# A change to a kernel

A Trainium2 kernel in raw Bass. Each change is traced through the code before it is run; then its result is given, and at the end why.

## The inputs

From the reference program:

~~~python
D_MODEL = 1024
BATCH = 1
SEQ = 512
DEPTH = 1
CHUNK = 64
HEAD_DIM = 64
D_MIX = D_MODEL
LRU_WIDTH = D_MIX // 2
LRU_BLOCKS = LRU_WIDTH // HEAD_DIM
LRU_BLOCK_DIM = LRU_WIDTH // LRU_BLOCKS
CONV_WIDTH = 4
LRU_C = 8.0
SWA_HEADS = D_MIX // 4 // HEAD_DIM
SWA_KV_HEADS = max(SWA_HEADS // 2, 1)
SWA_GROUP = SWA_HEADS // SWA_KV_HEADS
SWA_WIDTH = SWA_HEADS * HEAD_DIM
WINDOW = 128
SWA_NW = WINDOW // CHUNK
SB_HEADS = D_MIX // 4 // HEAD_DIM
SB_WIDTH = SB_HEADS * HEAD_DIM
SB_BLOCK = 128
SPLIT_SIZES = (LRU_WIDTH, LRU_WIDTH, SWA_WIDTH, SWA_KV_HEADS * HEAD_DIM, SWA_KV_HEADS * HEAD_DIM, SB_WIDTH, SB_WIDTH, SB_WIDTH)
PROJ_WIDTH = sum(SPLIT_SIZES)
NUM_BUCKETS = 32
MAX_DISTANCE = 128
N_EXPERTS = 32
TOP_K = 4
D_EXPERT = D_MODEL
SWIGLU_ALPHA = 1.702
SWIGLU_LIMIT = 7.0
MOE_BLOCK = 256
DN_ALPHA = (2 * DEPTH) ** 0.25
DN_BETA = (8 * DEPTH) ** -0.25
LN_EPS = 1e-5
RMS_EPS = 1e-6
kernel_name = 'hybrid_lru_swa_stickbreak_moe_deepnorm'
def setup_inputs(seed: int = 0) -> dict:
    key = jax.random.key(seed)
    k = jax.random.split(key, 32)
    L, D = DEPTH, D_MODEL
    def nrm(i, shape, scale):
        return scale * jax.random.normal(k[i], shape, jnp.float32)
    u = jax.random.uniform(k[31], (L, LRU_WIDTH), jnp.float32, 0.9, 0.999)
    a0 = u ** (1.0 / LRU_C)
    lru_lambda = jnp.log(a0) - jnp.log1p(-a0)
    return {
        'x': nrm(0, (BATCH, SEQ, D), 1.0),
        'ln_in_g': 1.0 + nrm(1, (D,), 0.02),
        'ln_in_b': nrm(2, (D,), 0.02),
        'rel_bias': nrm(3, (NUM_BUCKETS, SWA_HEADS), 0.5),
        'w_in': nrm(4, (L, D, PROJ_WIDTH), D ** -0.5),
        'b_in': nrm(5, (L, PROJ_WIDTH), 0.01),
        'conv_w': nrm(6, (L, CONV_WIDTH, LRU_WIDTH), CONV_WIDTH ** -0.5),
        'conv_b': nrm(7, (L, LRU_WIDTH), 0.01),
        'w_rg_a': nrm(8, (L, LRU_BLOCKS, LRU_BLOCK_DIM, LRU_BLOCK_DIM), LRU_BLOCK_DIM ** -0.5),
        'b_rg_a': nrm(9, (L, LRU_WIDTH), 0.01),
        'w_rg_x': nrm(10, (L, LRU_BLOCKS, LRU_BLOCK_DIM, LRU_BLOCK_DIM), LRU_BLOCK_DIM ** -0.5),
        'b_rg_x': nrm(11, (L, LRU_WIDTH), 0.01),
        'lru_lambda': lru_lambda,
        'sinks': nrm(12, (L, SWA_HEADS), 0.5),
        'grp_gain': 1.0 + nrm(13, (L, D_MIX), 0.02),
        'w_out': nrm(14, (L, D_MIX, D), DN_BETA * D_MIX ** -0.5),
        'b_out': nrm(15, (L, D), 0.01),
        'ln1_g': 1.0 + nrm(16, (L, D), 0.02),
        'ln1_b': nrm(17, (L, D), 0.02),
        'w_router': nrm(18, (L, D, N_EXPERTS), D ** -0.5),
        'b_router': nrm(19, (L, N_EXPERTS), 0.01),
        'w_exp_in': nrm(20, (L, N_EXPERTS, D, 2 * D_EXPERT), D ** -0.5),
        'b_exp_in': nrm(21, (L, N_EXPERTS, 2 * D_EXPERT), 0.01),
        'w_exp_out': nrm(22, (L, N_EXPERTS, D_EXPERT, D), DN_BETA * D_EXPERT ** -0.5),
        'b_exp_out': nrm(23, (L, N_EXPERTS, D), 0.01),
        'ln2_g': 1.0 + nrm(24, (L, D), 0.02),
        'ln2_b': nrm(25, (L, D), 0.02),
    }
def setup_inputs(seed=0):
    import zlib
    import numpy as np
    out = dict(_drawn_inputs(seed))
    spreads = {}
    factors = {'b_rg_a': 24.066,
     'b_rg_x': 8.0,
     'sinks': 7.746,
     'grp_gain': 3.163,
     'b_out': 3.976,
     'b_router': 3.049,
     'b_exp_in': 8.0,
     'b_exp_out': 8.0,
     'ln2_g': 8.094,
     'ln2_b': 7.99}
    for name, (base, spread) in spreads.items():
        noise = np.random.default_rng([zlib.crc32(name.encode()), seed]).standard_normal(out[name].shape)
        drawn = base * np.exp(spread * noise) if base else spread * noise
        out[name] = jnp.asarray(drawn.astype(out[name].dtype))
    for name, factor in factors.items():
        out[name] = (out[name] * factor).astype(out[name].dtype)
    return out
~~~

## The kernel

This version passes the check below. Parts that the changes do not touch are left out, as marked.

~~~python
import math
from contextlib import ExitStack
import concourse.bass as bass
import numpy as np
from concourse import mybir
F32 = mybir.dt.float32
F32R = mybir.dt.float32r
BF16 = mybir.dt.bfloat16
I32 = mybir.dt.int32
ALU = mybir.AluOpType
ACT = mybir.ActivationFunctionType
AX = mybir.AxisListType
P = 128
SEQ = 512
D = 1024
NT = SEQ // P
KD = D // P
LRU_TILES = 4
CHUNK = 64
NCH = SEQ // CHUNK
BKT = 32
NREL = 192
E = 32
# ... lines 24 to 40 left out
RAW = 12
PARTS = 4
CW = 2048
MIX_CHUNKS = 13
IN_CHUNKS = KD
# ... lines 46 to 54 left out
WIN_ORDER = [0, 1, 6, 7, 8, 4, 5, 2, 3]
IN_JOBS = [("x0", "x1"), ("x2", "x3"), ("bq0", "bq1"), ("bk0", "bk1"), ("bv0", "bv1"), ("sq0", "sq1"),
           ("sk", "sv"), ("g0", "g1"), ("g2", "g3")]
MIX_RAW = 4
C_ID = 0
# ... lines 60 to 68 left out
C_EPS = C_NEG_DUMP + 1
NCONST = C_EPS + 1
V_BIN = 0
# ... lines 72 to 77 left out
V_SINK = V_GAIN + 8
V_LNG = V_SINK + 2
# ... lines 80 to 84 left out
def t5_buckets():
    rel = np.arange(NREL) - (P - 1)
# ... lines 87 to 114 left out
GROUPS = [(512, (0, 1, 2, 3)), (256, (4, 5)), (256, (6, 7))]
NORM_ORDER = [0, 1, 2]
IN_ORDER_K = [k for g in NORM_ORDER for k in GROUPS[g][1]]
def normed_by(g):
    return sum(len(GROUPS[n][1]) for n in NORM_ORDER[:NORM_ORDER.index(g) + 1])
def sum_bank(i):
# ... lines 121 to 138 stand in the diff
    ctx = ExitStack()
    with ctx:
        def sem(name):
            return ctx.enter_context(nc.semaphore(name))
        def sb(name, shape, dt=F32, where=ctx):
            return where.enter_context(nc.sbuf_tensor(name, shape, dt))
# ... lines 145 to 156 stand in the diff
        gate_parts = sb("gate_parts", [P, NT, 3, E + 1], BF16)
        count = sb("count", [P, E])
        extra = sb("extra", [P, E])
        e_one = sb("e_one", [P, E])
        reach = sb("reach", [P, E])
        ov_int = sb("ov_int", [P, OVER + 1], I32)
# ... lines 163 to 166 left out
        ident = cst[:, C_ID:C_ID + P]
# ... lines 168 to 171 left out
        hi0 = sb("hi0", [P, CW], F32R, first_parts)
        lo0 = sb("lo0", [P, CW], F32R, first_parts)
        x0_hi = sb("x0_hi", [P, KD, SLOTS], F32R, first_parts)
        x0_lo = sb("x0_lo", [P, KD, SLOTS], F32R, first_parts)
        hi1 = sb("hi1", [P, CW], F32R, first_parts)
        first_parts.close()
# ... lines 178 to 196 stand in the diff
        band0 = mb("band0", [P, 2, P])
        tmp = mb("tmp", [P, SEQ])
# ... lines 199 to 222 left out
        top = mb("top", [P, NT, 8])
# ... lines 224 to 255 left out
        t_a, t_x = (raw[:, s, :].rearrange("p (c s) -> p c s", c=LRU_TILES) for s in (MIX_RAW, MIX_RAW + 1))
        rms = [kdup[:, 0, 0:SEQ], kdup[:, 1, 0:SEQ], tmp[:, :]]
        squares = [conv_in[:, c, 0:SEQ] for c in range(4)]
        squares += [vshift[:, 2 * c:2 * c + 2, :, :].rearrange("p a b c -> p (a b c)") for c in range(2)]
        squares += [sbk[:, c, :] for c in range(2)]
        scaled = [sbq[:, 2 * i:2 * i + 2, :].rearrange("p a s -> p (a s)") for i in range(2)]
# ... lines 262 to 280 stand in the diff
        sp_exp = sem("sp_exp")
        job_ready, job_copied = sem("job_ready"), sem("job_copied")
# ... lines 283 to 307 left out
        def wide(v):
            return bass.AP(tensor=v.tensor, offset=v.offset, ap=[[0, P], [1, D]])
        w_in, w_out = t["w_in"], t["w_out"]
        def mixer_chunk(g):
            if g < 9:
                src, c = w_in, WIN_ORDER[g]
            else:
                src, c = w_out, g % MIX_RAW
# ... lines 316 to 318 left out
        def ring_slot(c0):
            return (c0 + MIX_RAW) % RAW
        def raw_full(turn, c0):
            return 16 * (c0 // RAW + 1) + 16 * (EXP_CHUNKS // RAW) * turn
# ... lines 323 to 328 stand in the diff
                for i in range(NT):
                    sp.dma_start(x[:, i, :], t["x"][P * i:P * i + P, :]).then_inc(x_in[i], 16)
# ... lines 331 to 349 stand in the diff
                sp.wait_ge(lru_out, LRU_TILES)
                for s in range(MIX_RAW, MIX_RAW + 2):
                    ahead(s)
                sp.wait_ge(yn_ready, KD)
                for s in range(MIX_RAW + 2, RAW):
# ... lines 355 to 368 left out
                sp.dma_start(acc_dram[SEQ:SEQ + P, :], scaled_pad).then_inc(acc_out, 16)
# ... lines 370 to 373 left out
            def _(act):
                act.dma_start(vec[:, :], t["channel_params"]).then_inc(param_in, 16)
# ... lines 376 to 378 left out
                def normalise(i):
                    act.wait_ge(off0_ready, i + 1)
                    act.activation(x[:, i, :], x[:, i, :], ACT.Identity, scale=rstd[:, i:i + 1],
                                   bias=off0[:, i:i + 1]).then_inc(xn_ready, 1)
# ... lines 383 to 386 left out
                        normalise(i - 1)
                normalise(NT - 1)
# ... lines 389 to 395 stand in the diff
                act.wait_ge(zeroed, 1)
                def job(name):
                    n = JOB[name]
                    bank = psum[:, n % 4, :]
                    act.wait_ge(job_ready, n + 1)
                    kind, c = name[:-1], int(name[-1]) if name[-1].isdigit() else 0
                    if kind == "bq":
                        for b in range(2):
                            r = slice(64 * b, 64 * b + 64)
                            last = act.activation(sbq[r, 2 * c + b, :], bank[r, :], ACT.Identity, scale=0.125,
                                                  bias=q8[r, 2 + c:3 + c])
                    elif kind == "bk":
# ... lines 408 to 417 stand in the diff
                            last = act.activation(qbd[r, c, :, 64 * b:64 * b + 64],
                                                  bank[r, :].rearrange("p (c q) -> p c q", c=NCH), ACT.Identity,
                                                  scale=0.125, bias=q8[r, c:c + 1])
                    elif name == "sk":
                        for j in range(2):
                            r = slice(64 * j, 64 * j + 64)
# ... lines 424 to 429 stand in the diff
                    elif kind == "x":
                        last = act.activation(conv_in[:, c, 3:3 + SEQ], bank, ACT.Identity,
                                              bias=vec[:, V_BIN + c:V_BIN + c + 1])
                    elif kind == "g":
                        last = act.activation(y[:, c, :], bank, ACT.Gelu_apprx_tanh,
                                              bias=vec[:, V_BIN + 4 + c:V_BIN + 5 + c])
# ... lines 436 to 438 left out
                    elif kind == "q":
                        last = act.activation(rms[c], bank, ACT.Sqrt, scale=1.0 / GROUPS[c][0],
                                              bias=cst[:, C_EPS:C_EPS + 1])
                    elif kind == "v":
                        j = c // 2
                        for b in range(2):
                            r = slice(64 * b, 64 * b + 64)
                            src = bank[r, :].rearrange("p (c b q) -> p c b q", b=2, q=CHUNK)
# ... lines 447 to 449 left out
                    else:
                        dst = (t_a if c % 2 == 0 else t_x)[:, c // 2, :]
                        last = act.activation(dst, bank, ACT.Tanh, scale=0.5, bias=half_b[:, c:c + 1])
                    last.then_inc(job_copied, 1)
                def load_biases(h):
                    for m in range(3):
                        act.dma_start(bsrc[E * m:E * m + E, :], t["b_exp_in"][:, F * h:F * h + F]).then_inc(bsrc_in, 16)
                for what, n in STEPS:
# ... lines 458 to 467 stand in the diff
                        act.dma_start(rel_dram, rel_sb[:, None, :].broadcast_to([4, CHUNK, NREL])).then_inc(rel_out, 16)
                    elif what == "z":
# ... lines 470 to 485 left out
                        act.activation(lg, lg, ACT.Ln, bias=1.0).then_inc(z_logs, 1)
# ... lines 487 to 489 left out
                    elif what == "a" and n % 2:
                        act.wait_ge(av_ready, n // 2 + 1)
                        act.activation(y[:, 6 + n // 2, :], psum[:, 7, :], ACT.Copy).then_inc(av_copied, 1)
                    elif what == "lru" and n == 0:
                        act.wait_ge(rel_out, 16)
                        for h in range(4):
                            src = bass.AP(tensor=rel_dram.tensor, offset=CHUNK * NREL * h + CHUNK - 1,
                                          ap=[[NREL - 1, CHUNK], [1, P]])
                            act.dma_start(band[CHUNK * (h % 2):CHUNK * (h % 2) + CHUNK, h // 2, :], src).then_inc(band_in, 16)
                        for c in range(LRU_TILES):
                            if c == 0:
                                act.drain()
                                act.wait_ge(conv_ready, LRU_TILES)
                                act.wait_ge(job_ready, JOB["r7"] + 1)
                            act.activation(conv_in[:, c, 0:SEQ], t_a[:, c, :], ACT.Tanh, scale=pos_hs[:, c:c + 1],
                                           bias=pos_hs[:, c:c + 1])
                            act.drain()
                            act.activation(t_a[:, c, :], t_a[:, c, :], ACT.Exp, scale=neg_hs[:, c:c + 1],
                                           bias=neg_hs[:, c:c + 1]).then_inc(lru_exp, 1)
                    elif what == "lru" and n == 1:
                        for c in range(LRU_TILES):
                            act.wait_ge(lru_om, c + 1)
                            act.activation(conv_in[:, c, 0:SEQ], conv_in[:, c, 0:SEQ], ACT.Sqrt,
                                           scale=0.25).then_inc(lru_sqrt, 1)
                    elif what == "window":
# ... lines 515 to 518 left out
                        for j in range(2):
                            last = act.activation(esink[:, 8 * j:8 * j + 8], nmx[:, 8 * j:8 * j + 8], ACT.Exp,
                                                  bias=vec[:, V_SINK + j:V_SINK + j + 1])
                        last.then_inc(win_exp, 1)
                        load_biases(0)
                    elif what == "squares":
                        act.drain()
                        for c in GROUPS[n][1]:
                            if n == 0:
                                act.wait_ge(lru_out, c + 1)
                            act.activation(squares[c], y[:, c, :], ACT.Square).then_inc(y_sq, 1)
                act.wait_ge(bsrc_free, 1)
                load_biases(1)
                act.dma_start(gain_b, wide(t["ln1_g"])).then_inc(ln1_in, 16)
                act.dma_start(shift_b, wide(t["ln1_b"])).then_inc(ln1_in, 16)
                for i in range(NT + 1):
# ... lines 535 to 537 left out
                    if i == NT:
                        act.wait_ge(out_ready, 2 * NT)
                        act.wait_ge(raw_in[ring_slot(0)], 16)
                        act.activation(hi0[:, :], raw[:, ring_slot(0), :], ACT.Copy).then_inc(hi_done, 1)
                    if i:
                        act.wait_ge(h1T_ready, i)
                        act.activation(h1T[:, :, P * (i - 1):P * i],
                                       psum[:, 4:6, :].rearrange("p a (k s) -> p (a k) s", k=4),
                                       ACT.Copy).then_inc(h1T_copied, 1)
# ... lines 547 to 552 left out
                act.activation(hi1[:, :], raw[:, ring_slot(1), :], ACT.Copy).then_inc(hi_done, 1)
                act.wait_ge(x0_half_ready, 1)
                act.activation(x0_hi[:, 0:4, :], psum[:, 6, :].rearrange("p (b s) -> p b s", s=SLOTS),
                               ACT.Copy).then_inc(x0_half_hi, 1)
            @block.gpsimd
            def _(pool):
# ... lines 559 to 561 left out
                pool.memset(vpad[:, :, :, :], 0.0)
                pool.memset(conv_in[:, :, 0:3], 0.0)
# ... lines 564 to 594 stand in the diff
                        for k in range(m, 3):
                            rows = slice(E * k, E * k + E)
                            pool.drain()
                            pool.tensor_tensor(bsrc[rows, :], bsrc[rows, :], parts[rows, :], ALU.subtract)
# ... lines 599 to 619 left out
            def _(dve):
# ... lines 621 to 635 left out
                        offset(i - 1)
                offset(NT - 1)
# ... lines 638 to 644 stand in the diff
                dve.drain()
                dve.tensor_tensor(sp_a[:, :], sp_b[:, :], lam, ALU.max).then_inc(small_ready, 1)
                dve.tensor_scalar(sp_d[:, :], lam, -1.0, 0.0, ALU.mult, ALU.max)
                dve.tensor_scalar(q8[:, 0:2], vec[:, V_BIN + 8:V_BIN + 10], 0.125, None, ALU.mult)
                dve.tensor_scalar(q8[:, 2:4], vec[:, V_BIN + 12:V_BIN + 14], 0.125, None, ALU.mult)
# ... lines 650 to 673 left out
                def group_norm(g):
                    dve.wait_ge(job_copied, JOB[f"q{g}"] + 1)
# ... lines 676 to 680 left out
                for what, n in STEPS:
# ... lines 682 to 696 left out
                    elif what == "s":
# ... lines 698 to 700 left out
                        dve.tensor_tensor(z2, z2, psum[:, 5:7, 0:384], ALU.subtract).then_inc(sums_used, 1)
# ... lines 702 to 704 left out
                                dve.tensor_tensor_scan(xc[:, c, :], t_a[:, c, :], t_x[:, c, :], 0.0, ALU.mult, ALU.add)
                    elif (what, n) == ("job", "sk"):
# ... lines 707 to 714 stand in the diff
                        c = int(n[1])
                        dve.wait_ge(job_copied, JOB[n] + 1)
                        dve.tensor_scalar(xc[:, c, :], conv_in[:, c, 0:SEQ], vec[:, V_CONVW + c:V_CONVW + c + 1],
                                          vec[:, V_CONVB + c:V_CONVB + c + 1], ALU.mult, ALU.add)
# ... lines 719 to 724 left out
                    elif what == "window":
# ... lines 726 to 729 left out
                        dve.wait_ge(job_copied, JOB["w3"] + 1)
# ... lines 731 to 742 left out
                    elif what == "weights":
                        dve.wait_ge(win_exp, 1)
                        dve.tensor_tensor(psums[:, :], psums[:, :], esink[:, :], ALU.add)
                        dve.drain()
                        dve.reciprocal(psums[:, :], psums[:, :])
# ... lines 748 to 754 stand in the diff
                            dve.scalar_tensor_tensor(t_x[:, c, :], t_x[:, c, :], 1.0, xc[:, c, :], ALU.add, ALU.mult)
                            dve.drain()
                            dve.scalar_tensor_tensor(conv_in[:, c, 0:SEQ], tmp[:, :], 1.0, conv_in[:, c, 0:SEQ],
                                                     ALU.add, ALU.mult).then_inc(lru_om, 1)
                            dve.drain()
                    elif what == "lru" and n == 1:
                        for c in range(LRU_TILES):
                            dve.wait_ge(lru_sqrt, c + 1)
                            dve.tensor_tensor(t_x[:, c, :], t_x[:, c, :], conv_in[:, c, 0:SEQ], ALU.mult)
                    elif what == "lru" and n == 2:
                        dve.wait_ge(job_copied, JOB["g3"] + 1)
                        for c in range(LRU_TILES):
# ... lines 767 to 774 stand in the diff
                for i in range(NT):
                    for n in range(2):
# ... lines 777 to 792 left out
                    dve.tensor_tensor(x[:, i, :], x[:, i, :], shift_b, ALU.add).then_inc(h1_ready, 1)
# ... lines 794 to 804 left out
                dve.tensor_tensor(lo0[:, :], raw[:, ring_slot(0), :], hi0[:, :].bitcast(F32),
                                  ALU.subtract).then_inc(lo_done, 1)
# ... lines 807 to 814 left out
                dve.tensor_tensor(left[:, :, :], logit, top[:, :, 0:1].broadcast_to([P, NT, E]),
                                  ALU.subtract).then_inc(top_ready, 1)
# ... lines 817 to 871 left out
                dve.tensor_tensor(x0_lo[:, 0:4, :], psum[:, 6, :].rearrange("p (b s) -> p b s", s=SLOTS),
                                  x0_hi[:, 0:4, :].bitcast(F32), ALU.subtract).then_inc(x0_half_lo, 1)
            @block.tensor
            def _(pe):
                pe.wait_ge(cst_in, 16)
                for i in range(NT):
                    pe.wait_ge(xn_ready, i + 1)
                    for k in range(KD):
# ... lines 880 to 886 stand in the diff
                    if n >= 4:
                        pe.wait_ge(job_copied, n - 3)
                    if name[0] == "r":
# ... lines 890 to 892 left out
                        pe.matmul(bank, wrg[:, c // 2, c % 2, :], xc[:, c // 2, :], start=True,
                                  stop=True).then_inc(job_ready, 1)
                        return
                    if name[0] == "w":
# ... lines 897 to 901 left out
                        last.then_inc(job_ready, 1)
                        return
                    if name[0] == "q":
                        g = int(name[1])
                        tiles = GROUPS[g][1]
                        pe.wait_ge(y_sq, normed_by(g))
                        for c in tiles:
# ... lines 909 to 914 stand in the diff
                            last = pe.transpose(bank[:, P * i:P * i + P], prob[:, 4 * int(name[1]) + i, :], ident)
                        last.then_inc(job_ready, 1)
                        return
                    if name[0] == "v":
                        pe.wait_ge(vshift_ready, 1)
                        pe.wait_ge(job_copied, JOB[f"t{name[1]}"] + 1)
                        for i in range(4):
# ... lines 922 to 924 left out
                            last = pe.matmul(bank[:, P * i:P * i + P], v, prob[:, m, :], start=True, stop=True)
                        last.then_inc(job_ready, 1)
                        return
# ... lines 928 to 947 stand in the diff
                    pe.wait_ge(job_copied, JOB["bk1"] + 1)
                    if h:
# ... lines 950 to 956 left out
                def suffix_sums(h):
# ... lines 958 to 966 left out
                    pe.wait_ge(later_ready, h + 1)
                    pe.matmul(at(0, 2, 2), ones, later[:, 0:2, :].rearrange("p a s -> p (a s)"), start=False, stop=True)
# ... lines 969 to 975 stand in the diff
                        last = pe.matmul(psum[:, 7, P * b:SEQ], vpad[:, b, h, :], z[:, KOFF[b]:KOFF[b] + KEYS[b]],
                                         start=(h % 2 == 0 and b == 0), stop=(h % 2 == 1 and b == NT - 1))
                    last.then_inc(av_ready if h % 2 else even_done, 1)
                def project(i, h, ks):
                    b = sum_bank(i)
                    w = raw[:, 2 * h:2 * h + 2, :].rearrange("p s (k n) -> p s k n", k=KD)
                    for k in ks:
                        if i == 0 and h == 0:
                            pe.wait_ge(yn_ready, IN_ORDER_K.index(k) + 1)
                        if i == 0 and k == IN_ORDER_K[0]:
                            for s in (2 * h, 2 * h + 1):
                                pe.wait_ge(mix_in[s], MIX_FULL[s])
# ... lines 988 to 991 left out
                for what, n in STEPS:
                    if what == "job":
                        job(n)
                    elif what == "early":
                        pe.wait_ge(job_copied, JOB[EARLY_AFTER] + 1)
                        project(0, 0, IN_ORDER_K[:EARLY])
                    elif what == "rel":
                        pe.wait_ge(rel_in, 16)
                        pe.wait_ge(hT_even, KD // 2)
                        pe.wait_ge(hT_odd, KD // 2)
# ... lines 1002 to 1034 left out
                pe.wait_ge(job_copied, JOB[f"q{NORM_ORDER[-1]}"])
# ... lines 1036 to 1039 left out
                pe.wait_ge(job_copied, len(JOBS))
# ... lines 1041 to 1081 left out
        def eb(name, shape, dt=F32):
# ... lines 1083 to 1086 left out
        b_out = eb("b_out", [P, D])
# ... lines 1088 to 1092 left out
        lo = eb("lo", [P, PARTS, CW], F32R)
# ... lines 1094 to 1140 left out
        with ex, nc.Block() as block:
            @block.sync
            def _(sp):
                def load(src, turn, c0):
                    s = ring_slot(c0)
                    dst = raw[:, s, :]
                    if len(src.shape) == 3:
                        dst = dst.rearrange("p (k n) -> p k n", k=2)
                    sp.wait_ge(lo_done, stream(turn, c0) - (RAW - 1))
                    sp.dma_start(dst, src).then_inc(raw_in[s], 16)
# ... lines 1151 to 1159 left out
                def bias(v, e):
                    if not is_first(v):
                        sp.wait_ge(hidden_ready, v)
                    for n in range(4):
                        src = bias_dram[bass.ds(e, 1), n, :, :].rearrange("a m c -> (a m) c")
                        sp.dma_start(bias_in[32 * n:32 * n + 3, :], src).then_inc(bias_in_ready, 16)
                sp.wait_ge(plus_one_set, 1)
                bias(0, 0)
                half = RAW - IN_CHUNKS
# ... lines 1169 to 1182 left out
                def load_affine():
                    sp.dma_start(gain2, wide(t["ln2_g"])).then_inc(ln2_in, 16)
                    sp.dma_start(shift2, wide(t["ln2_b"])).then_inc(ln2_in, 16)
# ... lines 1186 to 1189 left out
                for i in range(NT):
                    sp.dma_start(b_out[E * i:E * i + E, :], t["b_exp_out"]).then_inc(b_out_in, 16)
# ... lines 1192 to 1225 left out
            def _(act):
# ... lines 1227 to 1242 left out
                def scale_y(v, turn, c0, col):
# ... lines 1244 to 1246 left out
                    act.activation(ye[:, :].rearrange("p (a n) -> p a n", a=2), psum[:, 4:6, :], ACT.Copy,
                                   scale=slot[:, col, 1:2]).then_inc(y_scaled, 1)
# ... lines 1249 to 1280 left out
                act.activation(y_hi.rearrange("p (a n) -> p a n", a=2), psum[:, 4:6, :], ACT.Copy,
                               scale=slot[:, 1, 1:2]).then_inc(y_hi_done, 1)
# ... lines 1283 to 1298 left out
                for i in range(NT):
                    act.wait_ge(var2_ready, i + 1)
                    act.activation(rstd2[:, i:i + 1], rstd2[:, i:i + 1], ACT.Sqrt).then_inc(std2_ready, 1)
                    if i < 2:
                        act.wait_ge(off_ready, i + 1)
                        b = SUM_BANK[i]
                        act.activation(s[:, i, :].rearrange("p (a n) -> p a n", a=2), psum[:, b:b + 2, :], ACT.Identity,
                                       scale=rstd2[:, i:i + 1], bias=off2[:, i:i + 1]).then_inc(normed, 1)
# ... lines 1307 to 1753 left out
~~~

## The check

Each version is built for the chip and then run in the instruction-level simulator with its race detector on. The run must end, and the outputs must be finite and agree with the reference within bounds. A version can fail by a data race, a semaphore race, a deadlock, NaN or inf, wrong values, a read of memory that it has not written, or a refusal by the build. The simulator fills memory that was never written with NaN and refuses most reads of bytes that still belong to an earlier tile.

## Change 1, to the kernel above

~~~diff
--- before.py
+++ after.py
@@ -121,18 +121,26 @@
     return 2 * ((i + FIRST_PAIR) % 2)
 def jobs(*names):
     return [("job", name) for name in names]
-STEPS = (jobs("x0") + [("rel", 0)] + jobs("x1", "x2", "x3", "bq0", "r0", "r1", "r2", "r3", "bq1")
-         + jobs("r4", "r5", "r6", "r7", "bk0", "bk1")
-         + [("z", 0)] + jobs("bv0") + [("lru", 0)] + jobs("bv1") + [("s", 0)] + jobs("sq0") + [("z", 1)]
-         + [("a", 0)] + jobs("sq1", "sk") + [("lru", 1), ("s", 1)] + jobs("sv") + [("z", 2)]
-         + [("a", 1)] + jobs("g0", "w0", "w1", "w2", "w3") + [("window", 0), ("s", 2), ("weights", 0)] + jobs("g1")
-         + [("z", 3), ("a", 2)] + jobs("g2", "g3", "t0", "t1", "t2", "t3") + [("lru", 2), ("squares", 0), ("s", 3)]
+def split(*names):
+    return [("split", name) for name in names]
+STEPS = (jobs("x0") + [("rel", 0)] + jobs("x1") + [("halves", 0)] + jobs("x2") + split("bq1") + jobs("x3") + split("bk0")
+         + jobs("bq0") + split("bk1") + jobs("r0", "r1", "r2", "r3", "bq1") + split("bv0") + jobs("r4", "r5", "r6", "r7")
+         + split("bv1", "sq0") + [("lru", 0), ("decay", 0)] + jobs("bk0") + split("sq1") + jobs("bk1")
+         + [("z", 0)] + jobs("bv0") + split("sk", "sv") + jobs("bv1", "u0") + [("s", 0)] + jobs("sq0", "u1") + [("z", 1)]
+         + [("a", 0)] + jobs("sq1") + split("g0", "g1", "g2") + jobs("sk") + [("lru", 1), ("s", 1)] + jobs("sv")
+         + split("g3") + [("z", 2)] + [("a", 1)] + jobs("u2", "g0", "w0", "w1", "w2", "w3")
+         + [("window", 0), ("s", 2), ("weights", 0)] + jobs("g1")
+         + [("z", 3)] + jobs("g2") + [("a", 2)] + jobs("g3", "t0", "t1", "t2", "t3")
+         + [("lru", 2), ("squares", 0), ("s", 3)]
          + jobs("q0", "v0", "v1", "v2", "v3") + [("norm", 0), ("squares", 1)] + jobs("q1") + [("a", 3), ("norm", 1)]
          + [("early", 0), ("squares", 2)] + jobs("q2") + [("norm", 2)])
+SPLITS = [name for what, name in STEPS if what == "split"]
+AFTER_USE = {"sq1": "bq1", "sk": "bk0", "sv": "bk1", "g0": "sq1", "g1": "bv0", "g2": "sq0", "g3": "sv"}
+TURNED = {"u0": "bv0", "u1": "bv1", "u2": "sv"}
 EARLY, EARLY_AFTER = 2, "v3"
 JOBS = [name for what, name in STEPS if what == "job"]
 JOB = {name: n for n, name in enumerate(JOBS)}
-FIRST_PAIR = 1
+FIRST_PAIR = 0
 assert JOB[f"q{NORM_ORDER[-1]}"] % 4 not in (sum_bank(0), sum_bank(0) + 1)
 DONE_WITH = [max(JOB[name] for name in names) + 1 for names in IN_JOBS]
 def hybrid_layer(nc, t, out):
@@ -145,12 +153,17 @@
         def dram(name, shape, dt=F32):
             return nc.dram_tensor(name, shape, dt, kind="Internal").ap()
         h1_dram = dram("h1_dram", [SEQ, D])
+        res_dram = dram("res_dram", [SEQ, D])
         acc_dram = dram("acc_dram", [SEQ + P, D])
         rel_dram = dram("rel_dram", [4, CHUNK, NREL])
         bias_dram = dram("bias_dram", [E, 4, 3, 512], BF16)
         psum = ctx.enter_context(nc.psum_tensor("banks", [P, 8, 512], F32))
         cst = sb("cst", [P, NCONST])
         vec = sb("vec", [P, NVEC])
+        def rounded(name, shape):
+            with ExitStack() as under:
+                return sb(name, shape, F32R, under)
+        w_low = rounded("w_low", [P, MIX_RAW, CW])
         raw = sb("raw", [P, RAW, CW])
         rank = sb("rank", [P, NT, E + 1])
         gate = sb("gate", [P, NT, E])
@@ -178,19 +191,21 @@
         mix = ExitStack()
         def mb(name, shape, dt=F32):
             return sb(name, shape, dt, mix)
+        y_halves = rounded("y_halves", [P, KD, SEQ])
         y = mb("y", [P, KD, SEQ])
+        h_hi = rounded("h_hi", [P, KD, SEQ])
         hT = mb("hT", [P, KD, SEQ])
+        affine_halves = rounded("affine_halves", [P, 2, KD, P])
         affine = mb("affine", [P, 2, D])
         gain_b, shift_b = affine[:, 0, :], affine[:, 1, :]
+        h_lo = rounded("h_lo", [P, KD, SEQ])
         x = mb("x", [P, NT, D])
         sbq = mb("sbq", [P, 4, SEQ])
         vpad = mb("vpad", [P, NT, 4, P])
         qbd = mb("qbd", [P, 2, NCH, P])
         bout_b = mb("bout_b", [P, D])
-        vrow = mb("vrow", [3 * E, 384])
-        vrow_parts = mb("vrow_parts", [3 * E, 384], BF16)
-        one_parts = mb("one_parts", [3 * E, P], BF16)
         relb = mb("relb", [BKT, 4])
+        half_b4 = rounded("half_b4", [P, KD, P])
         bias_parts = mb("bias_parts", [3 * E, 2 * F], BF16)
         rel_sb = mb("rel_sb", [4, NREL])
         band = mb("band", [P, 2, P])
@@ -262,19 +277,30 @@
         scaled += [vpad[:, 2 * i:2 * i + 2, :, :].rearrange("p a b c -> p (a b c)") for i in range(2)]
         scaled_pad = qbd[:, 0, :, :].rearrange("p a b -> p (a b)")
         h1T = hT
+        hF = y
+        def tile_pair(k):
+            return y_halves[:, k:k + 2, :].rearrange("p a (k n) -> p (a k) n", n=P)
+        first_gain, first_shift = affine_halves[:, 0, :, :], affine_halves[:, 1, :, :]
+        w_hi = {"bq1": first_gain, "bk0": first_shift, "bk1": tile_pair(4), "bv0": tile_pair(2), "bv1": tile_pair(6),
+                "sq0": half_b4[:, :, :], "sq1": first_gain, "sk": first_shift, "sv": tile_pair(4), "g0": first_gain,
+                "g1": tile_pair(2), "g2": half_b4[:, :, :], "g3": tile_pair(4)}
+        v_turned = {"bv0": y[:, 0, :], "bv1": y[:, 1, :], "sv": y[:, 0, :]}
+        chunk_of = {name: (g, half) for g, names in enumerate(IN_JOBS) for half, name in enumerate(names)}
         bsrc = qbd[0:3 * E, :, :, :].rearrange("p a b c -> p (a b c)")[:, 0:F]
         x_in = [sem(f"x_in{i}") for i in range(NT)]
         cst_in = sem("cst_in")
         first_set = sem("first_set")
         param_in = sem("param_in")
         rel_in, row_in, wide_in = sem("rel_in"), sem("row_in"), sem("wide_in")
-        vrow_in, vrow_ready = sem("vrow_in"), sem("vrow_ready")
         rel_ready, rel_copied, rel_out = sem("rel_ready"), sem("rel_copied"), sem("rel_out")
         band_in = sem("band_in")
         zeroed = sem("zeroed")
         var_ready, std_ready, off0_ready, xn_ready = sem("var_ready"), sem("std_ready"), sem("off0_ready"), sem("xn_ready")
         hT_ready, hT_even, hT_odd = sem("hT_ready"), sem("hT_even"), sem("hT_odd")
-        res_ready = sem("res_ready")
+        res_ready, bout_in = sem("res_ready"), sem("bout_in")
+        x_out, x_back = [sem(f"x_out{i}") for i in range(NT)], [sem(f"x_back{i}") for i in range(NT)]
+        h_hi_done, h_lo_done = sem("h_hi_done"), sem("h_lo_done")
+        w_hi_done, w_lo_done = sem("w_hi_done"), sem("w_lo_done")
         mix_in = [sem(f"mix_in{s}") for s in range(MIX_RAW)]
         raw_in = [sem(f"raw_in{s}") for s in range(RAW)]
         small_ready = sem("small_ready")
@@ -323,6 +349,12 @@
         MIX_FULL = [16 * len(range(s, MIX_CHUNKS, MIX_RAW)) for s in range(MIX_RAW)]
         def mixer_raw(g):
             return raw[:, g % MIX_RAW, :].rearrange("p (k n) -> p k n", k=KD)
+        def raw_half(name):
+            g, half = chunk_of[name]
+            return mixer_raw(g)[:, :, P * half:P * half + P]
+        def low_half(name):
+            g, half = chunk_of[name]
+            return w_low[:, g % MIX_RAW, :].rearrange("p (k n) -> p k n", k=KD)[:, :, P * half:P * half + P]
         with mix, nc.Block() as block:
             @block.sync
             def _(sp):
@@ -331,19 +363,23 @@
                 for g in range(MIX_CHUNKS):
                     if g == 1:
                         sp.dma_start(relb[:, :], t["rel_bias"]).then_inc(rel_in, 16)
-                        for r in range(0, 3 * E, E):
-                            sp.dma_start(vrow[r:r + 1, 0:128], t["b_in"][0:1, 1408:1536]).then_inc(vrow_in, 16)
-                            sp.dma_start(vrow[r:r + 1, 128:384], t["b_in"][0:1, 2048:2304]).then_inc(vrow_in, 16)
+                        sp.dma_start(gain_b, wide(t["ln_in_g"])).then_inc(wide_in, 16)
+                        sp.dma_start(shift_b, wide(t["ln_in_b"])).then_inc(wide_in, 16)
                         sp.dma_start(wrg[:, :, :, :], t["w_rg"]).then_inc(row_in, 16)
                     if g == MIX_RAW:
-                        sp.dma_start(gain_b, wide(t["ln_in_g"])).then_inc(wide_in, 16)
-                        sp.dma_start(shift_b, wide(t["ln_in_b"])).then_inc(wide_in, 16)
-                        sp.dma_start(bout_b[:, :], wide(t["b_out"])).then_inc(wide_in, 16)
+                        sp.dma_start(bout_b[:, :], wide(t["b_out"])).then_inc(bout_in, 16)
                         sp.dma_start(w_rt[:, :, :], t["w_router"].rearrange("(k p) e -> p k e", p=P)).then_inc(rt_in, 16)
                         sp.dma_start(b_rt[:, :], t["b_router"]).then_inc(rt_in, 16)
                     if g >= MIX_RAW:
                         sp.wait_ge(job_ready, DONE_WITH[g - MIX_RAW])
                     sp.dma_start(mixer_raw(g), mixer_chunk(g)).then_inc(mix_in[g % MIX_RAW], 16)
+                    if g == MIX_RAW:
+                        for i in range(NT):
+                            sp.wait_ge(res_ready, i + 1)
+                            sp.dma_start(res_dram[P * i:P * i + P, :], x[:, i, :]).then_inc(x_out[i], 16)
+                sp.wait_ge(job_ready, JOB["g3"] + 1)
+                for i in range(NT):
+                    sp.dma_start(x[:, i, :], res_dram[P * i:P * i + P, :]).then_inc(x_back[i], 16)
                 def ahead(s):
                     e, c = divmod((s - MIX_RAW) % RAW, IN_CHUNKS)
                     sp.dma_start(raw[:, s, :], t["w_exp_in"][e, P * c:P * c + P, :]).then_inc(raw_in[s], 16)
@@ -389,7 +425,7 @@
                 act.wait_ge(param_in, 16)
                 for k in range(0, KD, 2):
                     act.wait_ge(hT_ready, k + 1)
-                    act.activation(hT[:, k, :], psum[:, k, :], ACT.Identity, scale=vec[:, V_LNG + k:V_LNG + k + 1],
+                    act.activation(hF[:, k, :], psum[:, k, :], ACT.Identity, scale=vec[:, V_LNG + k:V_LNG + k + 1],
                                    bias=vec[:, V_LNB + k:V_LNB + k + 1]).then_inc(hT_even, 1)
                 act.wait_ge(small_ready, 1)
                 act.activation(sp_b[:, :], sp_a[:, :], ACT.Exp, scale=-1.0).then_inc(sp_exp, 1)
@@ -408,10 +444,12 @@
                         last = act.activation(sbk[:, c, :], bank, ACT.Identity,
                                               bias=vec[:, V_BIN + 14 + c:V_BIN + 15 + c])
                     elif kind == "bv":
-                        src = bank.rearrange("p (i j b d) -> p i j b d", i=2, j=2, b=2)
-                        dst = vpad[:, 2 * c:2 * c + 2, :, :].rearrange("p i (j b) d -> p i j b d", b=2)
+                        last = act.activation(v_turned[name], bank, ACT.Identity,
+                                              bias=vec[:, V_BIN + 16 + c:V_BIN + 17 + c])
+                    elif kind == "u" and c < 2:
+                        src = bank.rearrange("p (i b d) -> p i b d", i=NT, b=2)
                         for b in range(2):
-                            last = act.activation(dst[:, :, :, b, 64 * b:64 * b + 64], src[:, :, :, b, :], ACT.Copy)
+                            last = act.activation(vpad[:, :, 2 * c + b, 64 * b:64 * b + 64], src[:, :, b, :], ACT.Copy)
                     elif kind == "sq":
                         for b in range(2):
                             r = slice(64 * b, 64 * b + 64)
@@ -424,6 +462,8 @@
                             last = act.activation(kdup[r, j, CHUNK:CHUNK + SEQ], bank[r, :], ACT.Identity,
                                                   bias=vec[r, V_BIN + 10:V_BIN + 11])
                     elif name == "sv":
+                        last = act.activation(v_turned[name], bank, ACT.Identity, bias=vec[:, V_BIN + 11:V_BIN + 12])
+                    elif name == "u2":
                         src = bank.rearrange("p (i j d) -> p i j d", i=NT, j=2)
                         for b in range(2):
                             last = act.activation(vdup[:, :, :, 64 * b:64 * b + 64], src, ACT.Copy)
@@ -458,10 +498,22 @@
                     if what == "job":
                         if n == "bq0":
                             act.wait_ge(small_ready, 2)
-                        if n == "w0":
-                            act.wait_ge(res_ready, 1)
                         job(n)
+                    elif what == "halves":
+                        for a in range(2):
+                            act.activation(h_hi[:, 4 * a:4 * a + 4, :], hF[:, 4 * a:4 * a + 4, :], ACT.Copy).then_inc(h_hi_done, 1)
+                    elif what == "split":
+                        if n == SPLITS[0]:
+                            act.wait_ge(res_ready, NT)
+                        if n == "bk1":
+                            act.wait_ge(h_lo_done, NT)
+                        if n in AFTER_USE:
+                            act.wait_ge(job_ready, JOB[AFTER_USE[n]] + 1)
+                        g = chunk_of[n][0]
+                        act.wait_ge(mix_in[g % MIX_RAW], 16 * (g // MIX_RAW + 1))
+                        act.activation(w_hi[n], raw_half(n), ACT.Copy).then_inc(w_hi_done, 1)
                     elif what == "rel":
+                        act.wait_ge(hT_odd, KD // 2)
                         act.wait_ge(rel_ready, 1)
                         act.activation(rel_sb[:, :], psum[0:4, 4, 0:NREL], ACT.Copy).then_inc(rel_copied, 1)
                         act.wait_ge(rel_copied, 1)
@@ -564,31 +616,16 @@
                 pool.memset(kdup[:, :, 0:CHUNK], 0.0)
                 pool.drain()
                 pool.memset(vshift[0:64, 0, :, :], 0.0).then_inc(zeroed, 1)
-                pool.wait_ge(wide_in, 16 * 3)
+                pool.wait_ge(wide_in, 16 * 2)
                 pool.wait_ge(hT_ready, KD)
                 pool.wait_ge(xn_ready, NT)
                 for i in range(NT):
                     pool.tensor_tensor(x[:, i, :], x[:, i, :], gain_b, ALU.mult)
-                pool.drain()
-                for i in range(NT):
-                    last = pool.tensor_tensor(x[:, i, :], x[:, i, :], shift_b, ALU.add)
-                last.then_inc(res_ready, 1)
-                pool.memset(vrow_parts[:, :], 0.0)
-                pool.drain()
-                pool.memset(one_parts[:, :], 1.0)
-                pool.wait_ge(vrow_in, 16 * 6)
-                for m in range(3):
-                    for r in range(E * m, 3 * E, E):
-                        row = slice(r, r + 1)
-                        pool.drain()
-                        if m:
-                            pool.tensor_tensor(vrow[row, :], vrow[row, :], vrow_parts[row, :], ALU.subtract)
-                            pool.drain()
-                        last = pool.tensor_copy(vrow_parts[row, :], vrow[row, :])
-                last.then_inc(vrow_ready, 1)
-                pool.drain()
+                    pool.drain()
+                    pool.tensor_tensor(x[:, i, :], x[:, i, :], shift_b, ALU.add).then_inc(res_ready, 1)
                 def split_biases(h):
                     pool.wait_ge(bsrc_in, 16 * 3 * (h + 1))
+                    pool.wait_ge(job_ready, JOB["g2"] + 1)
                     parts = bias_parts[:, F * h:F * h + F]
                     pool.tensor_copy(parts, bsrc)
                     for m in range(1, 3):
@@ -638,7 +675,7 @@
                 dve.wait_ge(param_in, 16)
                 for k in range(1, KD, 2):
                     dve.wait_ge(hT_ready, k + 1)
-                    dve.tensor_scalar(hT[:, k, :], psum[:, k, :], vec[:, V_LNG + k:V_LNG + k + 1],
+                    dve.tensor_scalar(hF[:, k, :], psum[:, k, :], vec[:, V_LNG + k:V_LNG + k + 1],
                                       vec[:, V_LNB + k:V_LNB + k + 1], ALU.mult, ALU.add).then_inc(hT_odd, 1)
                 lam = vec[:, V_LAM:V_LAM + 4]
                 dve.tensor_scalar(sp_b[:, :], lam, -1.0, None, ALU.mult)
@@ -707,8 +744,18 @@
                         dve.wait_ge(job_copied, JOB["sk"] + 1)
                         dve.tensor_copy(kdup[64:128, 0, :], kdup[0:64, 0, :])
                         dve.tensor_copy(kdup[0:64, 1, :], kdup[64:128, 1, :]).then_inc(kdup_ready, 1)
-                    elif (what, n) == ("job", "sv"):
-                        dve.wait_ge(job_copied, JOB["sv"] + 1)
+                    elif what == "halves":
+                        dve.wait_ge(h_hi_done, 2)
+                        for i in range(NT):
+                            dve.wait_ge(x_out[i], 16)
+                            dve.tensor_tensor(h_lo[:, 2 * i:2 * i + 2, :], hF[:, 2 * i:2 * i + 2, :],
+                                              h_hi[:, 2 * i:2 * i + 2, :].bitcast(F32), ALU.subtract).then_inc(h_lo_done, 1)
+                    elif what == "split":
+                        dve.wait_ge(w_hi_done, SPLITS.index(n) + 1)
+                        dve.tensor_tensor(low_half(n), raw_half(n), w_hi[n].bitcast(F32),
+                                          ALU.subtract).then_inc(w_lo_done, 1)
+                    elif (what, n) == ("job", "u2"):
+                        dve.wait_ge(job_copied, JOB["u2"] + 1)
                         dve.tensor_copy(vshift[64:128, :, :, :], vdup[0:64, :, :, :])
                         dve.tensor_copy(vshift[0:64, 1:NT, :, :], vdup[64:128, 0:NT - 1, :, :]).then_inc(vshift_ready, 1)
                     elif what == "job" and n[0] == "x":
@@ -748,7 +795,7 @@
                         dve.drain()
                         dve.tensor_tensor(prob[:, :, :], prob[:, :, :],
                                           psums[:, :].unsqueeze(2).broadcast_to([P, 16, P]), ALU.mult).then_inc(win_prob, 1)
-                    elif what == "lru" and n == 0:
+                    elif what == "decay":
                         for c in range(LRU_TILES):
                             dve.wait_ge(lru_exp, c + 1)
                             dve.tensor_tensor(tmp[:, :], t_a[:, c, :], t_a[:, c, :], ALU.mult)
@@ -767,8 +814,9 @@
                             dve.tensor_tensor(y[:, c, :], y[:, c, :], xc[:, c, :], ALU.mult).then_inc(lru_out, 1)
                     elif what == "norm":
                         group_norm(n)
-                dve.wait_ge(res_ready, 1)
+                dve.wait_ge(bout_in, 16)
                 for i in range(NT):
+                    dve.wait_ge(x_back[i], 16)
                     dve.scalar_tensor_tensor(x[:, i, :], x[:, i, :], ALPHA_DN, bout_b[:, :], ALU.mult, ALU.add)
                 dve.drain()
                 dve.wait_ge(ln1_in, 32)
@@ -880,7 +928,6 @@
                         last = pe.transpose(psum[:, k, P * i:P * i + P], x[:, i, P * k:P * k + P], ident)
                         if i == NT - 1:
                             last.then_inc(hT_ready, 1)
-                chunk_of = {name: (g, half) for g, names in enumerate(IN_JOBS) for half, name in enumerate(names)}
                 def job(name):
                     n = JOB[name]
                     bank = psum[:, n % 4, :]
@@ -909,6 +956,12 @@
                             last = pe.matmul(bank, ones, squares[c], start=(c == tiles[0]), stop=(c == tiles[-1]))
                         last.then_inc(job_ready, 1)
                         return
+                    if name[0] == "u":
+                        pe.wait_ge(job_copied, JOB[TURNED[name]] + 1)
+                        for i in range(NT):
+                            last = pe.transpose(bank[:, P * i:P * i + P], v_turned[TURNED[name]][:, P * i:P * i + P], ident)
+                        last.then_inc(job_ready, 1)
+                        return
                     if name[0] == "t":
                         pe.wait_ge(win_prob, 1)
                         for i in range(4):
@@ -928,20 +981,19 @@
                     g, half = chunk_of[name]
                     w = mixer_raw(g)
                     pe.wait_ge(mix_in[g % MIX_RAW], 16 * (g // MIX_RAW + 1))
-                    if name[:2] in ("bv", "sv"):
-                        pe.wait_ge(vrow_ready, 1)
-                        tiles, lo, width, row = (range(2 * half, 2 * half + 2), 0, 256, 128) if name[0] == "b" else (
-                            range(NT), 128, 128, 0)
-                        for m, i in enumerate(tiles):
-                            o = bank[:, width * m:width * m + width]
-                            for k in range(KD):
-                                pe.matmul(o, hT[:, k, P * i:P * i + P], w[:, k, lo:lo + width], start=(k == 0), stop=False)
-                            last = pe.matmul(o, one_parts[:, :], vrow_parts[:, row:row + width], start=False, stop=True)
+                    if name in SPLITS:
+                        pe.wait_ge(h_lo_done, NT)
+                        pe.wait_ge(w_lo_done, SPLITS.index(name) + 1)
+                        top, low = w_hi[name], low_half(name)
+                        for k in range(KD):
+                            pe.matmul(bank, top[:, k, :], h_hi[:, k, :], start=(k == 0), stop=False)
+                            pe.matmul(bank, top[:, k, :], h_lo[:, k, :], start=False, stop=False)
+                            last = pe.matmul(bank, low[:, k, :], h_hi[:, k, :], start=False, stop=(k == KD - 1))
                     else:
                         for k in range(KD):
                             if name == JOBS[0]:
                                 pe.wait_ge(hT_odd if k % 2 else hT_even, k // 2 + 1)
-                            last = pe.matmul(bank, w[:, k, P * half:P * half + P], hT[:, k, :], start=(k == 0),
+                            last = pe.matmul(bank, w[:, k, P * half:P * half + P], hF[:, k, :], start=(k == 0),
                                              stop=(k == KD - 1))
                     last.then_inc(job_ready, 1)
                 def logits(h):
@@ -969,7 +1021,7 @@
                     pe.matmul(at(1, 3, 1), ones, later[:, 2, :], start=False, stop=True).then_inc(sums_ready, 1)
                 def values(h):
                     pe.wait_ge(w_ready, h + 1)
-                    pe.wait_ge(job_copied, JOB["bv1"] + 1)
+                    pe.wait_ge(job_copied, JOB["u1" if h >= 2 else "u0"] + 1)
                     if h == 2:
                         pe.wait_ge(av_copied, 1)
                     for b in range(NT):
~~~

### Trace

1. Hunks in order.
 - `STEPS` gains `halves`, `split`, `decay` and jobs `u0`-`u2`; `FIRST_PAIR` becomes 0.
 - `res_dram` is added. `rounded` makes F32R tensors whose stack closes at once: `w_low`, `y_halves`, `h_hi`, `affine_halves`, `h_lo`, `half_b4`. The `vrow` buffers go.
 - `hF = y`, `w_hi`, `v_turned` and new semaphores are added; `raw_half` and `low_half` are views of one chunk half.
 - SP loads gain and shift earlier, stores x and reloads it.
 - ACT writes `hF`, turns V, makes high halves and drops `res_ready` at `w0`.
 - Pool signals per tile; its bias split waits for `g2`.
 - DVE makes low halves and runs `decay`; its tail waits for `bout_in` and `x_back`.
 - PE gets three-product jobs and the `u` transposes; `values` waits for `u`.

2. Aliases. Each `rounded` tensor is freed before the next `sb`, so it lies under that tensor: `w_low` (32768 B) under `raw` (98304 B), `y_halves` under `y`, `h_hi` under `hT`, `affine_halves` under `affine` (8192 B each), `h_lo` under `x`, and `half_b4` (8·128·4 = 4096 B) under `bias_parts` (2F bf16). With F = 2048 the last holds 8192 B. `hi0` under `first_parts` has the same form. No space is added, and the three `vrow` tensors are gone.

3. Job numbers. x0-x3 = 0-3, bq0 4, r0-r3 5-8, bq1 9, r4-r7 10-13, bk0 14, bk1 15, bv0 16, bv1 17, u0 18, sq0 19, u1 20, sq1 21, sk 22, sv 23, u2 24, g0 25, w0-w3 26-29, g1 30, g2 31, g3 32, t0-t3 33-36, q0 37, v0-v3 38-41, q1 42, q2 43. `sum_bank(0)` = 0, and q2 is in bank 3, so the assert holds. `early` waits for job_copied 42 and opens bank 0, whose last job is v2 (40). q1 and q2 take banks 2 and 3, outside pair 0,1. The second pair is guarded by `pe.wait_ge(job_copied, len(JOBS))`; the project calls around it are not printed.

4. Is `hF` complete before `halves` on ACT? The odd rows come from DVE, and `act.wait_ge(hT_odd, KD // 2)` stands in `rel`. The even rows are ACT's own; `rel_ready` follows PE's wait on `hT_even` at 4, so their completion reaches ACT through that wait. The transposes into all eight banks ended before `hT_ready`.

5. Does `h_lo` destroy the residual? Trip i writes `h_lo[:, 2i:2i+2, :]`, 1024 floats, exactly `x[:, i, :]`. DVE waits `x_out[i]` at 16; that store waits `res_ready` i+1, incremented by Pool's add after a drain. Pool itself waited for `hT_ready` at 8, so the transposes no longer read x. For i = 0 and i = 3 the mapping is the same.

6. Reload. SP waits job_ready 33, g3, the last split job, so PE no longer reads `h_lo`. SP never waits on `x_out` itself, and two DMAs on one queue are not ordered, per the Trainium skill's DMA page. Is `res_dram` then read early? g3 follows PE's `h_lo_done` at 4, and DVE had waited for every `x_out` before those increments. The chain orders store before reload. DVE waits each `x_back[i]`.

7. Cycle around the store? SP at g = 4 waits job_ready 2 (x1), then `res_ready`. x0 and x1 need neither h_lo nor splits. Pool needs wide_in 32, issued at g = 1. ACT waits `res_ready` 4 at bq1 and `h_lo_done` 4 at bk1; DVE reaches `halves` after x1. No cycle forms.

8. Chunks in time for splits. bv (g = 4) needs x1; sq (5) needs x3; sk/sv (6) needs bq1 and is split after bv0; g0/g1 (7) needs bk1; g2/g3 (8) needs bv1. All those jobs precede the split. `mix_in` thresholds such as 32 for chunk 6 cannot mix with a later load, because that load waits for the job consuming the split.

9. In-place low halves. ACT reads `raw_half`, increments `w_hi_done`; DVE waits index+1, then subtracts into the same elements. bq0 is read raw from chunk 2, but only its other half, bq1, is split. PE waits `w_lo_done` in SPLITS order, the order both engines follow. The next DMA waits for both jobs.

10. High-half slots.
 - first_gain: bq1, then sq1, then g0. first_shift: bk0, then sk. `AFTER_USE` covers each reuse; the first write waits for Pool's `res_ready` 4.
 - y[4:6]: bk1, sv, g3. Its first write kills `hF`; ACT has already copied bq0, the last fp32 reader, and DVE's reads are closed by `h_lo_done`.
 - y[2:4]: bv0, then g1. ACT writes y[2] in job g2, after g1 was copied.
 - y[6:8]: bv1, finished before `a` 1 writes y[6].
 - half_b4: sq0, then g2; Pool waits `JOB["g2"] + 1` before writing `bias_parts`.

11. The removed `res_ready` wait at w0 could have guarded `affine`, if the window scores lie there (declaration not printed). ACT passes res_ready 4 at the first split, and g0, the last affine user, is copied just before w0. g1 to g3 hold no affine bytes.

12. Turned V. bv0 yields 128 channels by 512 tokens in y[0]; u0 transposes four squares, giving `p (i b d)`. ACT fills `vpad[:, :, 2c+b, 64b:64b+64]`, heads 0,1 for c = 0 and 2,3 for c = 1, as the old j,b layout did. `values` waits for u0 or u1. sv overwrites y[0] after u0's transposes; u2 precedes g0's write of y[0], and u1 precedes g1's of y[1]. In ACT's chain `u2` passes `c < 2` and finds its own branch. Bias columns 11, 16 and 17 match 1408/128 and 2048/128; whether `vec` carries all 18 depends on unprinted code, though 14 and 15 were in use.

13. Products hi·hi, hi·lo, lo·hi are all F32R on both operands, 512 fp32 columns, one bank, `start` only at the first. The dropped lo·lo term is tiny. The Trainium skill does not say how many bits F32R keeps; the expert code uses the same split.

14. `lru` 0 moves ahead of bk0 after r7; ACT keeps its drain, `conv_ready` and r7 waits. DVE `decay` directly follows in its order and waits for `lru_exp`, so `lru` 1 finds `lru_om` ready. `z` 3 stays before `a` 2, with only g2 between. Whether the unprinted tails of the step chains ignore the new names cannot be read.

15. Weighing: no printed line shows a fault. The riskiest new access is the reload over `h_lo` from `res_dram`, closed by job_ready for g3 together with `dve.wait_ge(x_out[i], 16)`. What remains is hidden aliases of y or affine and the width of `vec`. The forecast is a pass.

Verdict before the run: it passes the check (chance of passing: 77 in 100).

### Result

The version passed the check. It also gave the right result on a Trainium2 chip.

## Why change 1 passed

A near version failed with a semaphore race:

~~~text
SemaphoreRace: DVE (I-677) waits for semaphore $123 x_out >= 16, which can be met by SP (I-70) (incremented it to 16) and also by SP (I-76) (incremented it to 64): on hardware the wait may pass after either.
~~~

From that version to this one:

~~~diff
--- before.py
+++ after.py
@@ -298,5 +298,6 @@
         var_ready, std_ready, off0_ready, xn_ready = sem("var_ready"), sem("std_ready"), sem("off0_ready"), sem("xn_ready")
         hT_ready, hT_even, hT_odd = sem("hT_ready"), sem("hT_even"), sem("hT_odd")
-        res_ready, x_out, x_back, bout_in = sem("res_ready"), sem("x_out"), sem("x_back"), sem("bout_in")
+        res_ready, bout_in = sem("res_ready"), sem("bout_in")
+        x_out, x_back = [sem(f"x_out{i}") for i in range(NT)], [sem(f"x_back{i}") for i in range(NT)]
         h_hi_done, h_lo_done = sem("h_hi_done"), sem("h_lo_done")
         w_hi_done, w_lo_done = sem("w_hi_done"), sem("w_lo_done")
@@ -376,8 +377,8 @@
                         for i in range(NT):
                             sp.wait_ge(res_ready, i + 1)
-                            sp.dma_start(res_dram[P * i:P * i + P, :], x[:, i, :]).then_inc(x_out, 16)
+                            sp.dma_start(res_dram[P * i:P * i + P, :], x[:, i, :]).then_inc(x_out[i], 16)
                 sp.wait_ge(job_ready, JOB["g3"] + 1)
                 for i in range(NT):
-                    sp.dma_start(x[:, i, :], res_dram[P * i:P * i + P, :]).then_inc(x_back, 16)
+                    sp.dma_start(x[:, i, :], res_dram[P * i:P * i + P, :]).then_inc(x_back[i], 16)
                 def ahead(s):
                     e, c = divmod((s - MIX_RAW) % RAW, IN_CHUNKS)
@@ -747,5 +748,5 @@
                         dve.wait_ge(h_hi_done, 2)
                         for i in range(NT):
-                            dve.wait_ge(x_out, 16 * (i + 1))
+                            dve.wait_ge(x_out[i], 16)
                             dve.tensor_tensor(h_lo[:, 2 * i:2 * i + 2, :], hF[:, 2 * i:2 * i + 2, :],
                                               h_hi[:, 2 * i:2 * i + 2, :].bitcast(F32), ALU.subtract).then_inc(h_lo_done, 1)
@@ -816,5 +817,5 @@
                 dve.wait_ge(bout_in, 16)
                 for i in range(NT):
-                    dve.wait_ge(x_back, 16 * (i + 1))
+                    dve.wait_ge(x_back[i], 16)
                     dve.scalar_tensor_tensor(x[:, i, :], x[:, i, :], ALPHA_DN, bout_b[:, :], ALU.mult, ALU.add)
                 dve.drain()
~~~

The easiest place to break is the reuse of `x` as `h_lo`. DVE may overwrite `x[:, i, :]` only when store i to `res_dram` has finished. Each store has its own semaphore, `.then_inc(x_out[i], 16)`, and `dve.wait_ge(x_out[i], 16)` can be met only by that store's full count.

The near version put all four stores on one `x_out` and waited for `16 * (i + 1)`. SP issues store i after `res_ready` i+1, without waiting for the earlier store to land. The message shows the first wait, 16, reachable by SP (I-70), likely store 0, and by SP (I-76), which brought the count to 64 = 4·16, so likely store 3. The Trainium skill's DMA page gives the chip's rule: up to 16 engines finish independently and post +1 each, so a later store's early completions can fill the count of an earlier one. DVE could then write `h_lo` over rows that store 0 is still reading, and a wrong residual would return (not run on a chip).

`x_back` had the same sharing and would likely have been refused next; `dve.wait_ge(x_back[i], 16)` closes it. The reload itself is ordered after the stores through DVE's waits, `h_lo_done` and `job_ready` for g3.

The trace in hindsight. The forecast was right. Step 5 decided it: store i, its own wait at 16, and exactly `x[:, i, :]` overwritten. Step 6 correctly carried that order to the reload, and step 15 named the same line. Neither asked why four semaphores are needed, so the danger of one shared count stayed unstated. Step 2 has one false figure: `load_biases` covers the 2048 columns of `b_exp_in` in two parts of `F`, so F is 1024, not 2048, and `bias_parts` holds 2·1024·2 = 4096 B. `half_b4`, also 4096 B, fits it exactly, so the conclusion stands but without the spare room that the step gave it. The recounted job numbers (v3 41, q2 43), the chunk-6 threshold 32 and `sum_bank(0)` = 0 all agree. Steps 11, 12 and 14 left doubts on unprinted lines: aliases of `affine`, the width of `vec`, and the tails of the step chains. The pass, on the simulator and with right values on the chip, shows no failure from any of them. Step 13's doubt about F32R precision is settled for this check's bounds.

To carry over. When a change issues several DMAs without waiting for each to land and a consumer waits per transfer, check that each transfer has its own semaphore; a shared count with rising thresholds does not say which transfer landed.
